# A change to a kernel

A Trainium2 kernel in Tile. Each change is traced through the code before it is run; then its result is given, and at the end why.

## The inputs

From the reference program:

~~~python
D_MODEL = 1024
BATCH = 1
SEQ = 128
DEPTH = 2
DEC_BATCH = 1
DEC_SEQ = 512
PAST_LEN = 128
F32 = jnp.float32
GRID_W = 64
N_MOD = 9
D_FF = 2816
NORM_EPS = 1e-6
HEAD_NORM_EPS = 1e-5
RWKV_LN_EPS = 64e-5
ROPE_BASE = 10000.0
W_A = 512
H_A = 4
DK_A = W_A // H_A
DV_A = W_A // H_A
CHUNK_A = 64
W_B = 512
NB_B = 8
BS_B = W_B // NB_B
CONV_B = 4
CONV_PAD_LEFT = 2
LRU_C = 8.0
W_C = 512
GS_C = 16
G_C = W_C // GS_C
N_C = 64
W_D = 512
HD_D = 64
H_D = W_D // HD_D
R_W = 64
R_A = 64
R_G = 128
IN_EVEN = 4 * W_A + 2 * W_B
IN_ODD = W_C + 4 * W_D
MIX_OUT = W_A + W_B
kernel_name = 'bidir_hybrid_flow_step'
_first_inputs = setup_inputs
_narrow_inputs = setup_inputs
~~~

The reference program's inputs, by name, type and shape:

~~~text
x_prompt: float32 [1, 128, 1024]
x_sample: float32 [1, 512, 1024]
state_l0_ret: float32 [1, 2, 4, 128, 128]
state_l0_lru: float32 [1, 2, 512]
state_l1_s5: float32 [1, 2, 2, 32, 64]
state_l1_rwkv: float32 [1, 2, 8, 64, 64]
c: float32 [1, 1024]
c_ctx: float32 [1024]
mod_w: float32 [2, 1024, 9216]
mod_b: float32 [2, 9216]
norm_g: float32 [2, 3, 1024]
ffn1_w13: float32 [2, 1024, 5632]
ffn1_w2: float32 [2, 2816, 1024]
ffn2_w13: float32 [2, 1024, 5632]
ffn2_w2: float32 [2, 2816, 1024]
final_norm: float32 [1024]
l0_w_in: float32 [1024, 3072]
l0_w_out: float32 [1024, 1024]
l0_ret_decay: float32 [2, 4]
l0_conv_w: float32 [4, 512]
l0_conv_b: float32 [512]
l0_lru_lam: float32 [2, 512]
l0_lru_wa: float32 [2, 8, 64, 64]
l0_lru_ba: float32 [2, 512]
l0_lru_wx: float32 [2, 8, 64, 64]
l0_lru_bx: float32 [2, 512]
l1_w_in: float32 [1024, 2560]
l1_w_out: float32 [1024, 1024]
l1_s5_a_re: float32 [2, 32, 64]
l1_s5_a_im: float32 [2, 32, 64]
l1_s5_log_dt: float32 [2, 32]
l1_s5_b_re: float32 [2, 32, 64, 16]
l1_s5_b_im: float32 [2, 32, 64, 16]
l1_s5_c_re: float32 [2, 32, 16, 64]
l1_s5_c_im: float32 [2, 32, 16, 64]
l1_s5_d: float32 [512]
l1_glu_w: float32 [512, 512]
l1_glu_b: float32 [512]
l1_rw_mu: float32 [6, 512]
l1_rw_w0: float32 [2, 512]
l1_rw_w1: float32 [2, 512, 64]
l1_rw_w2: float32 [2, 64, 512]
l1_rw_a0: float32 [2, 512]
l1_rw_a1: float32 [2, 512, 64]
l1_rw_a2: float32 [2, 64, 512]
l1_rw_g1: float32 [512, 128]
l1_rw_g2: float32 [128, 512]
l1_rw_kk: float32 [512]
l1_rw_ka: float32 [512]
l1_rw_rk: float32 [512]
l1_ln_w: float32 [512]
l1_ln_b: float32 [512]
~~~

## The kernel

This version passes the check below. Parts that the changes do not touch are left out, as marked.

~~~python
import math
from contextlib import ExitStack
import numpy as np
import concourse.bass as bass
import concourse.tile as tile
from concourse import mybir
F32 = mybir.dt.float32
F32R = mybir.dt.float32r
F16 = mybir.dt.float16
I32 = mybir.dt.int32
AF = mybir.ActivationFunctionType
ALU = mybir.AluOpType
PSUM = bass.MemoryType.PSUM
DRAM = bass.MemoryType.DRAM
P = 128
D = 1024
KT = D // P
LS = 512
LP = 128
T = LS + LP
HALF = T // 2
DFF = 2816
NF = DFF // P
GROUPS = [7, 7, 6]
GL = 2
SEVEN = {(0, 2): 12, (1, 2): 5}
RAWS = 5
PIECES = 8
SEGS = ((0, LS), (LS, T))
HCOLS = (((0, HALF, 0),), ((0, LS - HALF, 0), (LS - HALF, HALF, 1)))
EPS = 1e-6
def _vec_layout():
    off, n = {}, 0
    for name, cols in (
        ("norm_g", 48), ("mod_b", 144), ("final_norm", 8), ("c", 8), ("c_ctx", 8),
        ("l0_conv_w", 16), ("l0_conv_b", 4), ("l0_lru_lam", 8), ("l0_ret_decay", 8),
        ("l0_lru_ba", 8), ("l0_lru_bx", 8), ("state_l0_lru", 8),
        ("l1_glu_b", 4), ("l1_rw_mu", 24), ("l1_rw_w0", 8), ("l1_rw_a0", 8), ("l1_rw_kk", 4),
        ("l1_rw_ka", 4), ("l1_rw_rk", 4), ("l1_ln_w", 4), ("l1_ln_b", 4),
    ):
        off[name] = n
        n += cols
    return off, n
VOFF, VCOLS = _vec_layout()
def pack(x):
    f = np.ascontiguousarray
    def fm(a):
        a = np.asarray(a)
        n = a.shape[-1] // P
        return np.moveaxis(a.reshape(a.shape[:-1] + (n, P)), -1, 0).reshape(P, -1)
# ... lines 51 to 67 left out
    def out_w(n, w, order):
        w = w.reshape(KT, P, 4, 256)[order]
        out[n + "a"] = f(w[:6].transpose(2, 1, 0, 3)).reshape(4, P, 6 * 256)
        out[n + "b"] = f(w[6:].transpose(1, 2, 0, 3)).reshape(P, 2048)
# ... lines 72 to 83 left out
    def lora_in(a):
        return np.moveaxis(a, 0, 1).reshape(4, P, P) if a.ndim == 3 else a.reshape(4, P, P)
# ... lines 86 to 92 left out
    def modes(a):
        a = np.asarray(a)
        r = a.shape[3:]
        a = a.reshape((2, 4, 4, 2, 64) + r)
        a = np.moveaxis(a, (3, 4, 1, 0, 2), (0, 1, 2, 3, 4))
        return a.reshape((P, 32) + r)
# ... lines 99 to 112 left out
def _consts1():
# ... lines 114 to 116 left out
    def lev(b):
        m = ((s // (2 * b) == t // (2 * b)) & (s // b % 2 == 0) & (t // b % 2 == 1)).astype(np.float32)
        m2 = ((s // (2 * b) == t // (2 * b)) & (s // b % 2 == 1) & (t // b % 2 == 0)).astype(np.float32)
        return [m, m2]
    u1, l1 = lev(1)
    parts = (("t1", [(l1 - eq) / 256, (u1 - eq) / 256]), ("lv", [(m - eq) / 256 for m in lev(1)]),
             ("ly", [np.tile((lev(b)[d] - eq).reshape(P, 32 // b, 2, b)[:, :, 1 - d].reshape(P, 32), (1, 2)) / 256
# ... lines 124 to 135 left out
def _qperm():
    p = np.arange(P)
    half, axis, fr = p // 64, p // 32 % 2, p % 32
    return axis * 64 + half * 32 + fr
QPERM = _qperm()
QINV = np.argsort(QPERM)
# ... lines 142 to 162 left out
OUTS = [("y", (KT, P, T)), ("ret", (2, 4, P, P)), ("lru", (P, 8)), ("s5", (P, 64)), ("rwkv", (4, P, P))]
def unpack(r):
    y = np.ascontiguousarray(r["y"].reshape(D, T).T)
    ret = r["ret"][:, :, QINV][None]
    lru = r["lru"].reshape(P, 2, 4).transpose(1, 2, 0).reshape(1, 2, 512)
    s5 = r["s5"].reshape(2, 64, 2, 4, 2, 4).transpose(4, 2, 3, 5, 0, 1).reshape(1, 2, 2, 32, 64)
    rwkv = r["rwkv"].reshape(4, 2, 64, 2, 64).transpose(3, 0, 1, 4, 2).reshape(1, 2, 8, 64, 64)
    f = np.ascontiguousarray
    return tuple(f(a) for a in (y[None, LS:], y[None, :LS], ret, lru, s5, rwkv))
def build(nc, tc, I, O):
    ctx = ExitStack()
    with ctx:
        _build(nc, tc, I, O, ctx)
def _build(nc, tc, I, O, ctx):
    ec = ctx.enter_context
    uid = [0]
    def nm(s):
        uid[0] += 1
        return f"{s}_{uid[0]}"
    cst = ec(tc.tile_pool(name="cst", bufs=1))
    sm = ec(tc.tile_pool(name="sm", bufs=2))
    sp = ec(tc.tile_pool(name="sp", bufs=42))
    psp = ec(tc.tile_pool(name="psp", bufs=4, space=PSUM))
    psa = ec(tc.tile_pool(name="psa", bufs=2, space=PSUM))
    psm = ec(tc.tile_pool(name="psm", bufs=2, space=PSUM))
    dram = ec(tc.tile_pool(name="dram", bufs=1, space=DRAM))
    W = {}
    def open_pool(key, name):
        st = ExitStack()
        W[key] = st.enter_context(tc.tile_pool(name=nm(name), bufs=2, side="right", reuse_waits="tile"))
        W[key + "_st"] = st
    def close_pool(key):
        if key in W:
            W.pop(key + "_st").close()
            del W[key]
    open_pool("wp", "wp")
    def slot(dt=F32):
        return sp.tile([P, T], dt, tag="s", name=nm("s"))
    def tmp():
        return sm.tile([P, HALF], F32, tag="t", name=nm("t"), bufs=8)
    def bank(pool, cols, tag):
        return pool.tile([P, cols], F32, tag=tag, name=nm(tag))
    ACT, DVE, PL, PE = nc.scalar, nc.vector, nc.gpsimd, nc.tensor
    def hs_(h):
        return slice(h * HALF, (h + 1) * HALF)
    vec = cst.tile([P, VCOLS], F32, name="vec")
    nc.sync.dma_start(vec, I["vec"])
    def vcol(name, i=0, n=1):
        o = VOFF[name] + i
        return vec[:, o:o + n]
    W["cen"] = cst.tile([P, P], F32, name="cen")
    ones = cst.tile([P, P], F32, name="ones")
    DVE.memset(ones, 1.0)
    ident = cst.tile([P, P], F32, name="ident")
# ... lines 217 to 219 left out
    warm = cst.tile([P, 1], F32, name="warm")
    zero = cst.tile([P, 1], F32, name="zero")
    warmed = []
    epsn = cst.tile([P, 1], F32, name="epsn")
    DVE.memset(epsn, EPS)
    x = [None] * KT
    def load_x(src):
        for d in range(KT):
            x[d] = slot()
            nc.sync.dma_start(x[d], src[d])
    cT = cst.tile([P, KT, 32], F32, name="cT")
# ... lines 231 to 234 left out
    def open_mw():
        open_pool("mw", "mw")
        sel = W["sel"] = W["mw"].tile([P, 2, 32], F32, name=nm("sel"), tag="sel", bufs=1)
        DVE.memset(sel, 0.0)
        for s in range(2):
            DVE.memset(sel[:, s, s:s + 1], 1.0)
    def mod_weight(l, j, k):
        w = W["mw" if "mw" in W else "wp"].tile([P, D], F32, tag="mw", name=nm("mw"), bufs=6 if "mw" in W else 2)
        nc.sync.dma_start(w, I["mod_w"][l, k * P:(k + 1) * P, j * D:(j + 1) * D])
        return w
    def first_mods(q):
        m2 = [cst.tile([P, KT, 2], F32, name=f"mod0_{j}") for j in range(2)] if q == 0 else [modT[0, j] for j in range(2)]
        ps = bank(psm, 256, "m")
        for k in range(KT):
            w = W["mw"].tile([P, 2, 512], F32, tag="mw", name=nm("mw"), bufs=6)
# ... lines 250 to 266 left out
    def mod_steps(l, j):
        acc = [W["mw"].tile([P, D], F32, tag=f"ma{s}", name=nm("ma"), bufs=1) for s in range(2)]
# ... lines 269 to 282 left out
    def mod_end(l, j, ps):
        m = cst.tile([P, KT, 2], F32, name=f"mod{l}_{j}")
# ... lines 285 to 295 left out
    def gate(l, i):
        m = modT[l, 3 * i + 2]
        if i == 1:
            return m
        s = cst.tile([P, KT, 2], F32, name=f"hg{l}_{i}")
        DVE.tensor_scalar_mul(s, m, 0.5)
        return s
    def load_piece(src):
        raw = W["wp"].tile([P, 512], F32, tag="raw", name=nm("raw"), bufs=RAWS)
        n = math.prod(src.shape[1:])
        r = raw[:, :n]
        nc.sync.dma_start(r.rearrange("p (d n) -> p d n", d=src.shape[1]) if len(src.shape) == 3 else r, src)
        return r
    def split_piece(raw, eng=None):
        n = raw.shape[1]
        hi, lo = (W["wp"].tile([P, 512], F32R, tag=t, name=nm(t), bufs=PIECES)[:, :n] for t in ("whi", "wlo"))
        ACT.copy(hi, raw)
        (eng or DVE).tensor_sub(lo, raw, hi.bitcast(F32))
        return hi, lo
    def weight(src, cols=2048, eng=None):
        ws = [split_piece(load_piece(src[:, o:min(o + 512, cols)]), eng) for o in range(0, cols, 512)]
        return lambda o, n=P: [t[:, o % 512:o % 512 + n] for t in ws[o // 512]]
    def load_in_slots(src):
        raws = [slot() for _ in range(4)]
        for i, t in enumerate(raws):
            nc.sync.dma_start(t[:, :512], src[:, i * 512:i * 512 + 512])
        return raws
    def weight_in_slots(raws, quarters=False):
        ws = [None] * 4
        for i in (0, 2, 1, 3) if quarters else range(4):
            raw, hi, lo = raws[i], slot(F32R), slot(F32R)
            ACT.copy(hi[:, :512], raw[:, :512])
            PL.tensor_sub(lo[:, :512], raw[:, :512], hi[:, :512].bitcast(F32))
            ws[i] = hi, lo
        if quarters:
            return lambda k, o: [t[:, k % 4 * P:k % 4 * P + P] for t in ws[o // P * 2 + k // 4]]
        return lambda k, o: [t[:, k % 2 * 256 + o:k % 2 * 256 + o + P] for t in ws[k // 2]]
    def part(w):
        return lambda k, o: w(k * 256 + o)
    def part13(w):
        return lambda k, o: w(o * KT + k * P)
    def split(src, hi, lo, eng=None):
        (DVE.tensor_copy if eng is DVE else ACT.copy)(hi, src)
        DVE.tensor_sub(lo, src, hi.bitcast(F32))
    def split_slot(src, scale=None):
        hi, lo = slot(F32R), slot(F32R)
        if scale is None:
            split(src, hi, lo)
        else:
            ACT.mul(hi, src, scale)
            DVE.scalar_tensor_tensor(lo, src, scale, hi.bitcast(F32), ALU.mult, ALU.subtract)
        return hi, lo
    def mm3(ps, whi, wlo, xhi, xlo, start, stop, **kw):
        PE.matmul(ps, whi, xhi, start=start, stop=False, **kw)
        PE.matmul(ps, whi, xlo, start=False, stop=False, **kw)
        PE.matmul(ps, wlo, xhi, start=False, stop=stop, **kw)
    ON_DVE = ((1, 1, 1, 0, 1, 1, 1, 0), (1, 0, 1, 0, 1, 0, 1, 0))
    class Norm:
        def __init__(self, l=None, i=None):
            self.acc, self.r = slot(), slot()
            self.final = l is None
            self.hs, self.ls = [], []
            self.l, self.i = l, i
            self.seven = SEVEN.get((l, i), 2 * NF)
        def modulate(self, k0=0, k1=KT):
            l, i = self.l, self.i
            self.shift = modT[l, 3 * i]
            if k0 == 0:
                self.scale = cst.tile([P, KT, 2], F32, name=f"ns{l}_{i}")
            g = vcol("norm_g", l * 24 + i * KT + k0, k1 - k0)
            DVE.scalar_tensor_tensor(self.scale[:, k0:k1, :], modT[l, 3 * i + 1][:, k0:k1, :], 1.0,
                                     g.unsqueeze(2).to_broadcast([P, k1 - k0, 2]), ALU.add, ALU.mult)
        def sq(self, d, h):
            c = hs_(h)
            if d == 0:
                ACT.activation(self.acc[:, c], x[d][:, c], AF.Square)
            else:
                t = tmp()
                ACT.activation(t, x[d][:, c], AF.Square)
                DVE.tensor_add(self.acc[:, c], self.acc[:, c], t)
        def stat(self, h):
            c, r = hs_(h), self.r
            ps = bank(psm, HALF, "m")
            PE.matmul(ps, ones, self.acc[:, c], start=True, stop=True)
            v, y, t = tmp(), tmp(), tmp()
            DVE.tensor_scalar(v, ps, -0.5 / D, -0.5 * EPS, ALU.mult, ALU.add)
            if h == 0 and warmed:
                ACT.activation(y, v, AF.Abs_reciprocal_sqrt, scale=-2.0, bias=zero)
            else:
                ACT.activation(y, v, AF.Abs_reciprocal_sqrt, scale=-2.0)
            DVE.tensor_mul(t, y, y)
            DVE.tensor_mul(t, t, v)
            DVE.scalar_tensor_tensor(r[:, c], t, 1.5, y, ALU.add, ALU.mult)
        def apply(self, h, ks=range(KT)):
            c, r = hs_(h), self.r
            for k in ks:
                if self.final:
                    if h == 0:
                        self.hs.append(slot())
                        PL.tensor_mul(self.hs[k][:, c], x[k][:, c], r[:, c])
                        continue
                    if k >= 4:
                        self.finish(k)
                    o = self.hs[k][:, c]
                    DVE.scalar_tensor_tensor(o, x[k][:, c], vcol("final_norm", k), r[:, c], ALU.mult, ALU.mult)
                    nc.sync.dma_start(O["y"][k][:, c], o)
                    continue
                if h == 0:
                    self.hs.append(slot(F32R))
                    self.ls.append(slot(F32R))
                if ON_DVE[h][k]:
                    t = tmp()
                    for a, b, s in HCOLS[h]:
                        DVE.scalar_tensor_tensor(
                            t[:, a:b], x[k][:, c][:, a:b], self.scale[:, k, s:s + 1],
                            r[:, c][:, a:b], ALU.mult, ALU.mult)
                    for a, b, s in HCOLS[h]:
                        hi, lo = self.hs[k][:, c][:, a:b], self.ls[k][:, c][:, a:b]
                        ACT.activation(hi, t[:, a:b], AF.Identity, bias=self.shift[:, k, s:s + 1])
                        DVE.scalar_tensor_tensor(lo, t[:, a:b], self.shift[:, k, s:s + 1], hi.bitcast(F32),
                                                 ALU.add, ALU.subtract)
                    continue
                xr, hf = tmp(), tmp()
                (PL if k % 2 else DVE).tensor_mul(xr, x[k][:, c], r[:, c])
                for a, b, s in HCOLS[h]:
                    ACT.activation(hf[:, a:b], xr[:, a:b], AF.Identity,
                                   bias=self.shift[:, k, s:s + 1], scale=self.scale[:, k, s:s + 1])
                split(hf, self.hs[k][:, c], self.ls[k][:, c], DVE if k % 4 == 2 else ACT)
        def quarters(self):
            open_pool("xt", "xt")
            h0, h1 = hs_(0), hs_(1)
            def new(n, dt):
                return W["xt"].tile([P, T], dt, tag="x", name=nm(n), bufs=18)
            self.T = []
            for k in range(4):
                ab = a, b = new("xa", F32), new("xb", F32)
                for t, i in zip(ab, (k, 4 + k)):
                    DVE.tensor_add(t, self.hs[i].bitcast(F32), self.ls[i].bitcast(F32))
                DVE.tensor_sub(a[:, h0], a[:, h1], a[:, h0])
                DVE.tensor_sub(a[:, h1], b[:, h1], a[:, h1])
                DVE.tensor_sub(b[:, h1], b[:, h1], a[:, h0])
                DVE.tensor_sub(b[:, h0], b[:, h0], b[:, h1])
                for t in ab:
                    hi, lo = new("th", F32R), new("tl", F32R)
                    split(t, hi, lo)
                    self.T.append((hi, lo))
                yield
        def right(self, q, k):
            src, h = {"11": (0, 0), "21": (1, 0), "22": (1, 1), "1": (2, 0), "3": (2, 1), "4": (3, 0), "2": (3, 1)}[q]
            hi, lo = (self.hs[4 * src + k], self.ls[4 * src + k]) if src < 2 else self.T[2 * k + src - 2]
            return hi[:, hs_(h)], lo[:, hs_(h)]
        def finish(self, k):
            o = self.hs[k][:, hs_(0)]
            ACT.mul(o, o, vcol("final_norm", k))
            nc.sync.dma_start(O["y"][k][:, hs_(0)], o)
    def add_res(d, h, ps, g):
        c0 = h * HALF
        for a, b, s in HCOLS[h]:
            DVE.scalar_tensor_tensor(x[d][:, c0 + a:c0 + b], ps[:, a:b], g[:, d, s:s + 1],
                                     x[d][:, c0 + a:c0 + b], ALU.mult, ALU.add)
    def last_pass(w, hl, g, nxt):
        for h in range(2):
            c = hs_(h)
            for d in range(KT):
                ps = bank(psa, HALF, "acc") if d % 2 else bank(psp, HALF, "gu")
                for i in range(2):
                    mm3(ps, *w(2 * (d // 2) + i, d % 2 * P), hl[i][0][:, c], hl[i][1][:, c], i == 0, i == 1)
                add_res(d, h, ps, g)
                if nxt is not None:
                    nxt.sq(d, h)
                    if h == 0 and d == 6:
                        ACT.activation(warm, x[d][:, :1], AF.Abs_reciprocal_sqrt, scale=0.0, bias=epsn)
                        DVE.tensor_scalar_mul(zero, warm, 0.0)
                        warmed.append(1)
                    if h == 1 and d == 1:
                        nxt.stat(0)
                        nxt.apply(0)
        if nxt is not None:
            if nxt.final:
                for k in range(4):
                    nxt.finish(k)
            nxt.stat(1)
    def ffn(l, which, n, gt, mk_next):
        hs, ls = n.hs, n.ls
        f0, quarters = 0, []
        def up7(src, g):
            a11, a21, a22, a12 = (load_piece(src[:, o:o + 512]) for o in (0, 1024, 1536, 512))
            def new():
                return W["xt"].tile([P, 512], F32, tag="sum", name=nm("sum"), bufs=4)
            s1, s2, s4 = new(), new(), new()
            A = {}
            A["11"] = split_piece(a11)
            DVE.tensor_add(s1, a21, a22)
            DVE.tensor_sub(s2, s1, a11)
            A["s2"] = split_piece(s2)
            DVE.tensor_sub(a21, a11, a21)
            A["s3"] = split_piece(a21)
            A["s1"] = split_piece(s1)
            A["12"] = split_piece(a12)
            A["22"] = split_piece(a22)
            DVE.tensor_sub(s4, a12, s2)
            A["s4"] = split_piece(s4)
            def prod(ps, left, right, start):
                for k in range(4):
                    o = slice(k * P, k * P + P)
                    mm3(ps, A[left][0][:, o], A[left][1][:, o], *n.right(right, k), start and k == 0, k == 3,
                        skip_group_check=True)
            pa, pb, pc, pd = bank(psp, HALF, "gu"), bank(psm, HALF, "m"), bank(psp, HALF, "gu"), bank(psp, HALF, "gu")
            prod(pa, "11", "11", True)
            prod(pb, "s2", "2", True)
            u2, u3 = tmp(), tmp()
            ACT.copy(u2, pa)
            DVE.tensor_add(u2, u2, pb)
            prod(pc, "s3", "3", True)
            DVE.tensor_add(u3, u2, pc)
            prod(pd, "s1", "1", True)
            DVE.tensor_add(u3, u3, pd)
            prod(pa, "12", "21", False)
            sg = tmp()
            ACT.activation(sg, pa, AF.Silu)
            prod(pc, "22", "4", False)
            t0 = tmp()
            DVE.tensor_add(t0, u2, pc)
            DVE.tensor_mul(t0, sg, t0)
            split(t0, g[0][:, hs_(0)], g[1][:, hs_(0)])
            prod(pd, "s4", "22", False)
            DVE.tensor_add(u2, u2, pd)
            ACT.activation(u2, u2, AF.Silu)
            DVE.tensor_mul(u3, u2, u3)
            split(u3, g[0][:, hs_(1)], g[1][:, hs_(1)])
        for G in GROUPS + [GL]:
            hl = []
            def up(w, g, h, together):
                c = hs_(h)
                pg, pu = bank(psp, HALF, "gu"), bank(psp, HALF, "gu")
                todo = [(ps, o, k) for ps, o in ((pg, 0), (pu, P)) for k in range(KT)]
                if together:
                    todo.sort(key=lambda q: q[2])
                for ps, o, k in todo:
                    mm3(ps, *w(k, o), hs[k][:, c], ls[k][:, c], k == 0, k == KT - 1)
                sg, gf = tmp(), tmp()
                ACT.activation(sg, pg, AF.Silu)
                DVE.tensor_mul(gf, sg, pu)
                split(gf, g[0][:, c], g[1][:, c])
            f = f0
            while f < f0 + G:
                src = I[f"w13_{which}"][l]
                if f == n.seven - 3:
                    if l == 0:
                        end_prep()
                    quarters.append(n.quarters())
                if quarters:
                    next(quarters[0], None)
                    next(quarters[0], None)
                if f >= n.seven:
                    hl.append((slot(F32R), slot(F32R)))
                    up7(src[f], hl[-1])
                    f += 1
                    extra()
                    extra_prep()
                    continue
                if f == 0 and (l, which) == (0, 1):
                    ws = [n.w0]
                elif f == 0:
                    ws = [n.w0, part13(weight(src[1], eng=PL))]
                else:
                    ws = [part13(weight(src[f], eng=PL if f < 2 else DVE))]
                gs = [(slot(F32R), slot(F32R)) for _ in ws]
                for h in range(2):
                    for w, g in zip(ws, gs):
                        up(w, g, h, f == 0 and w is n.w0)
                    if f == 0 and h == 0:
                        n.apply(1)
                hl.extend(gs)
                f += len(ws)
                for _ in ws:
                    extra()
                    extra_prep()
            if f0 + G + GL == NF:
                finish_mods()
                nxt = mk_next(load=True)
            if f0 + G == NF:
                if quarters:
                    close_pool("xt")
                src = I[f"w2_{which}"][l, :, :, f0 * 256:].rearrange("d p n -> p d n")
                ws = [split_piece(load_piece(src[:, d:d + 1, :])) for d in range(4)]
                nxt = nxt()
                last_pass(lambda k, o: [t[:, k % 2 * 256 + o:k % 2 * 256 + o + P] for t in ws[k // 2]], hl, gt(), nxt)
                return nxt
            for dp in range(D // 256):
                extra()
                w = weight(I[f"w2_{which}"][l, dp, :, f0 * 256:(f0 + G) * 256], G * 256)
                for e in range(2):
                    for h in range(2):
                        c = hs_(h)
                        ps = bank(psa, HALF, "acc")
                        for i in range(G):
                            mm3(ps, *w(i * 256 + e * P), hl[i][0][:, c], hl[i][1][:, c], i == 0, i == G - 1)
                        add_res(2 * dp + e, h, ps, gt())
            f0 += G
    def lazy_gate(l, i):
        got = []
        def get():
            if not got:
                got.append(gate(l, i))
            return got[0]
        return get
    xs = [dram.tile([P, T], F32, name=f"xs{d}") for d in range(KT)]
    def spill_x():
        for d in range(KT):
            nc.sync.dma_start(xs[d], x[d])
    def proj(w, e, h, hs, ls, pool, tag):
        c = hs_(h)
        ps = bank(pool, HALF, tag)
        for k in range(KT):
            mm3(ps, *w(k, e * P), hs[k][:, c], ls[k][:, c], k == 0, k == KT - 1)
        return ps, c
# ... lines 613 to 629 left out
    def out_last(hl, name, g, nxt, w=None):
        w = w or part(weight(I[name + "b"]))
        nxt = nxt()
        last_pass(w, hl, g, nxt)
        return nxt
# ... lines 635 to 664 left out
    def params0():
        lsg = cst.tile([P, 16], F32, name="lsg0")
        o = VOFF["l0_lru_lam"]
        log_sigmoid(lsg, vec[:, o:o + 16], 16)
        c4 = L0["c4"] = cst.tile([P, 8], F32, name="c4")
        DVE.tensor_scalar_mul(c4, lsg[:, 0:8], 4.0)
        L0["lg"] = lsg[:, 8:16]
        hb = L0["hb"] = cst.tile([P, 16], F32, name="hb")
        o = VOFF["l0_lru_ba"]
        DVE.tensor_scalar_mul(hb, vec[:, o:o + 16], 0.5)
    def mix0(n, mk_next):
# ... lines 676 to 678 left out
        mc = mst.enter_context(tc.tile_pool(name="mc0", bufs=1))
        c0 = mc.tile([P, 2818], F32, name="c0")
        nc.sync.dma_start(c0, I["c0"])
        s0 = mc.tile([P, 1024], F32, name="s0")
        nc.sync.dma_start(s0, I["ret_s0"])
        def C(n):
            o, w = C0[n]
            return c0[:, o:o + w]
# ... lines 687 to 693 left out
                def cw(j):
                    return vcol("l0_conv_w", j * 4 + t)
# ... lines 696 to 703 left out
        lru = cst.tile([P, 8], F32, name="lru")
# ... lines 705 to 707 left out
        def lru_gates(tp, d):
            if not gws:
                for i in range(2):
                    g = mc.tile([P, 1024], F32, name=f"gw{i}")
# ... lines 712 to 749 left out
        def qk_proj(i, tp, out):
            sc = 1.0 if i else P ** -0.5
            w = part(weight(I["w_in0"][2 * i + tp]))
            for e in range(2):
# ... lines 754 to 766 left out
                out.append(t)
        q, k, vt = [], [], []
        qk_proj(0, 0, q)
        lru_gates(0, 0)
# ... lines 771 to 780 left out
        for b in range(5):
# ... lines 782 to 786 left out
            ACT.copy(v[:, :512], ps)
            vt.append(v)
        cen = W["cen"]
        DVE.tensor_scalar_add(cen, ident, -1.0 / P)
        epsh = cst.tile([P, 1], F32, name="epsh")
        DVE.memset(epsh, 1e-5)
        kd = cst.tile([P, 8], F32, name="kd")
        for d, n_ in ((0, "kf"), (1, "kb")):
            ACT.activation(kd[:, 4 * d:4 * d + 4], lg[:, 4 * d:4 * d + 4], AF.Exp, scale=C(n_))
        def ret_head(hd):
            lf, lb = lg[:, hd:hd + 1], lg[:, 4 + hd:5 + hd]
            dt = mc.tile([P, 7 * P], F32, tag="dt", name=nm("dt"), bufs=1)
            d0 = mc.tile([P, P], F32, tag="d0", name=nm("d0"), bufs=1)
# ... lines 800 to 822 left out
            for jb in range(4):
                PE.matmul(po, vt[jb][:, vs], pr[jb][:, :LS], start=(jb == 0), stop=False)
            PE.matmul(po, s0[:, hd * P:(hd + 1) * P], qf[:, :LS], start=False, stop=False)
            PE.matmul(po, s0[:, (4 + hd) * P:(5 + hd) * P], qb[:, :LS], start=False, stop=True)
            PE.matmul(pp, vt[4][:, vs], pr[0][:, LS:], start=True, stop=True)
            of = slot()
            ACT.copy(of[:, :LS], po)
# ... lines 830 to 832 left out
            kt = mc.tile([P, P], F32, tag="kt", name=nm("kt"), bufs=1)
            ACT.copy(kt, pk)
            for d in range(2):
                vd = mc.tile([P, P], F32, tag="vd", name=nm("vd"), bufs=2)
                DVE.tensor_scalar_mul(vd, vt[4][:, vs], kd[:, 4 * d + hd:4 * d + hd + 1])
                pf = bank(psm, P, "m")
                PE.matmul(pf, kt, vd, start=True, stop=True)
                sf = mc.tile([P, P], F32, tag="sf", name=nm("sf"), bufs=2)
                ACT.copy(sf, pf)
# ... lines 842 to 853 left out
        def gated(i, tp, fn, dst):
            w = part(weight(I["w_in0"][i + tp]))
            for e in range(2):
                y = dst[2 * tp + e]
                for h in range(2):
                    ps, cs = proj(w, e, h, hs, ls, psp, "gu")
                    t = tmp()
                    ACT.activation(t, ps, fn)
                    DVE.tensor_mul(y[:, cs], y[:, cs], t)
# ... lines 863 to 875 left out
    def s5_params():
        nonlocal s5t
        s5t = s5st.enter_context(tc.tile_pool(name="s5t", bufs=1))
        def t(n, c=32, tag=None):
            return s5t.tile([P, c], F32, name=nm(f"s5_{n}"), tag=tag or f"s5_{n}")
        prm = cst.tile([P, 160], F32, name="s5prm")
        nc.sync.dma_start(prm, I["s5p"])
        are, aim, ldt = prm[:, 0:32], prm[:, 32:64], prm[:, 64:96]
        MAGIC = 12582912.0
        def exp_acc(dst, src, tag):
# ... lines 886 to 896 left out
            ni = s5t.tile([P, 32], I32, name=f"s5_{tag}i")
# ... lines 898 to 904 left out
        rho = cst.tile([P, 32], F32, name="s5rho")
# ... lines 906 to 920 left out
        PI = 3.1415925
# ... lines 922 to 946 left out
        a8 = cst.tile([P, 64], F32, name="s5a8")
        DVE.tensor_mul(a8[:, 0:32], rho, cs[:, 32:64])
        DVE.tensor_mul(a8[:, 32:64], rho, sn[:, 32:64])
        dd = s5t.tile([P, 128], F32, name="s5dd")
        nc.sync.dma_start(dd, I["s5d"])
        S5.update(prm=prm, rho=rho, a8=a8, ar=ar, ai=ai, fr=fr, fi=fi, cs=cs, sn=sn, dd=dd,
                  binj=[dram.tile([P, 1024], F32, name=f"dbinj{i}") for i in range(8)],
                  ca=[dram.tile([P, 1024], F32, name=f"dca{i}") for i in range(8)],
                  e=[dram.tile([P, 640], F32, name=f"de{i}") for i in range(8)],
                  tz=[dram.tile([P, T + 384], F32, name=f"dtz{i}") for i in range(4)],
                  us=[dram.tile([P, T], F32, name=f"dus{i}") for i in range(4)],
                  ys=[dram.tile([P, T], F32, name=f"dys{i}") for i in range(4)])
    def bc3(a, n):
        return a.unsqueeze(2).to_broadcast([a.shape[0], a.shape[1], n])
    def s5_prep(ft, d):
        hf = ft * 2 + d
        qs = slice(hf * 4, hf * 4 + 4)
        bcr = s5t.tile([P, 4, 4, 16], F32, name=nm("bcr"), tag="bcr")
        nc.sync.dma_start(bcr, I["s5bc"][hf].rearrange("p (q k s) -> p q k s", q=4, k=4))
        def pair(v, n=32):
            return S5[v][:, qs].unsqueeze(2).to_broadcast([P, 4, n])
        p1 = s5t.tile([P, 4, 2, 16], F32, name=nm("p1"), tag="p1")
        p2 = s5t.tile([P, 4, 2, 16], F32, name=nm("p2"), tag="p2")
        def f2(a):
            return a.rearrange("p q r s -> p q (r s)")
        bb = s5t.tile([P, 4, 2, 32], F32, name=nm("bb"), tag="bb")
# ... lines 973 to 977 left out
        bp = s5t.tile([P, 4, 2, 8, 16], F32, name=nm("bp"), tag="bp")
# ... lines 979 to 986 left out
        for i in range(2):
# ... lines 988 to 991 left out
            bt = s5t.tile([P, 512], F32, name=nm("bt"), tag="bt")
            ACT.copy(bt, ps)
            nc.sync.dma_start(S5["binj"][hf][:, i * 512:(i + 1) * 512], bt)
        ca = s5t.tile([P, 4, 2, 9, 16], F32, name=nm("ca"), tag="ca")
# ... lines 996 to 1017 left out
        if d == 0:
            kp = s5t.tile([P, 2, 15, 16], F32, name=nm("kp"), tag="kp")
# ... lines 1020 to 1033 left out
        e = s5t.tile([P, 4, 2, 64], F32, name=nm("e"), tag="e")
        DVE.memset(e[:, :, 0, 0:1], 1.0)
        DVE.memset(e[:, :, 1, 0:1], 0.0)
        e1 = s5t.tile([P, 4, 2, 32], F32, name=nm("e1"), tag="e1")
        e2 = s5t.tile([P, 4, 2, 32], F32, name=nm("e2"), tag="e2")
# ... lines 1039 to 1048 left out
        eo = s5t.tile([P, 4, 2, 80], F32, name=nm("eo"), tag="bt")
# ... lines 1050 to 1056 left out
    def s5_main(ft, us, mp, zs):
# ... lines 1058 to 1063 left out
        for d in range(2):
            hf = ft * 2 + d
            bi, ca = (mp.tile([P, 4, 2, P], F32, name=nm(n_), tag=n_, bufs=4) for n_ in ("bi", "cam"))
# ... lines 1067 to 1092 left out
            def v(a, k=0):
                return a[:, k * 320:(k + 1) * 320].rearrange("p (q b) -> p q b", q=4)
# ... lines 1095 to 1129 left out
        for q in range(4):
            def out(gi, lhs, rhs, start, stop, r0):
                for c in range(2):
                    PE.matmul(pss[gi][64 * c:64 * c + 64, q * 80:(q + 1) * 80], lhs[:, 64 * c:64 * c + 64], rhs,
                              start=start, stop=stop, tile_position=(r0, 64 * c))
# ... lines 1135 to 1137 left out
            for d in range(2):
                for r in range(2):
                    for gi in range(2):
                        rows = slice(64 * gi, 64 * gi + 64)
                        k = r * 320 + q * 80
                        out(gi, cas[d][rows, q, r, :], hh[d][rows, k:k + 80], False, d == 1 and r == 1, 64 * gi)
        yield
        for gi in range(2):
# ... lines 1146 to 1157 left out
    KAPPA = math.exp(-0.5)
    def mix1(n, mk_next):
        hs, ls = n.hs, n.ls
        spill_x()
        def vd(name, n):
            return cst.tile([P, n], F32, name=nm(name))
# ... lines 1164 to 1188 left out
        def shift_sum(zt):
            s_ = slot()
            DVE.tensor_add(s_[:, 1:T - 1], zt[:, 0:T - 2], zt[:, 2:T])
            DVE.tensor_copy(s_[:, 0:LS + 1:LS], zt[:, 1:LS + 2:LS])
            DVE.tensor_copy(s_[:, LS - 1:T:LP], zt[:, LS - 2:T - 1:LP])
            return s_
        def step(q):
            while q:
                if next(q[0], q) is not q:
                    return
                q.pop(0)
        kt, rt, vt = [], [], []
        def mixed(i, j, out):
            w = part(weight(I["w_in1"][i], eng=PL))
            for e in range(2):
                z = slot()
                for h in range(2):
                    ps, cs = proj(w, e, h, hs, ls, psp, "gu")
                    ACT.copy(z[:, cs], ps)
                    yield
                t = 2 * ((i - 2) % 2) + e
                s_ = shift_sum(z)
                ACT.mul(z, z, omu[:, 4 * j + t:4 * j + t + 1])
                DVE.scalar_tensor_tensor(z, s_, hmu[:, 4 * j + t:4 * j + t + 1], z, ALU.mult, ALU.add)
                out.append(z)
        bo = cst.tile([P, P], F32, name="bo")
# ... lines 1215 to 1219 left out
        lw = lst.enter_context(tc.tile_pool(name="lora", bufs=1))
        lw2 = lw.tile([P, 3, 512], F32, name="lw2")
        nc.sync.dma_start(lw2, I["lw2"].rearrange("p (a m) -> p a m", a=3))
        xin = [[], [], []]
        lw1s = [slot() for _ in range(3)]
        for j in range(3):
            nc.sync.dma_start(lw1s[j][:, :512], I["lw1"][:, j * 512:(j + 1) * 512])
        for t, z in enumerate(first_two(n, I["w_in1"][9])):
            s_ = shift_sum(z)
            DVE.scalar_tensor_tensor(s_, s_, 0.5, z, ALU.mult, ALU.subtract)
            for j in range(3):
                o = slot()
                DVE.scalar_tensor_tensor(o, s_, vcol("l1_rw_mu", 12 + 4 * j + t), z, ALU.mult, ALU.add)
                xin[j].append(o)
        ut = pair_proj(0) + pair_proj(1)
        hid = []
        def hidden():
            for j in range(3):
                lw1, o = lw1s.pop(0), slot()
                for h in range(2):
                    c = hs_(h)
                    ps = bank(psm, HALF, "m")
                    for k in range(4):
                        PE.matmul(ps, lw1[:, k * P:(k + 1) * P], xin[j][k][:, c], start=(k == 0), stop=(k == 3))
                    if j == 1:
                        ACT.copy(o[:, c], ps)
                    else:
                        ACT.activation(o[:, c], ps, AF.Tanh, scale=1.0 if j == 0 else 0.5)
                    yield
                if j == 2:
                    PL.tensor_scalar(o, o, 0.5, 0.5, ALU.mult, ALU.add)
                hid.append(o)
            del xin[:]
        class Pair:
            pass
        pairs_ = []
        for p in range(4):
            m = Pair()
            m.p, m.ready = p, False
            pairs_.append(m)
        def rsqrt(v):
            y, t = tmp(), tmp()
            ACT.activation(y, v, AF.Abs_reciprocal_sqrt, scale=-2.0)
            PL.tensor_mul(t, y, y)
            PL.tensor_mul(t, t, v)
            return y, t
        def keys_of(m):
            kk = m.kk = slot()
            ACT.mul(kk, kt[m.p], vcol("l1_rw_kk", m.p))
            for h in range(2):
                c = hs_(h)
                sq = tmp()
                ACT.activation(sq, kk[:, c], AF.Square)
                ps = bank(psm, HALF, "m")
                PE.matmul(ps, bo, sq, start=True, stop=True)
                DVE.tensor_scalar(sq, ps, 1e-24, -0.5, ALU.max, ALU.mult)
                y, t = rsqrt(sq)
                yield
                DVE.tensor_mul(kk[:, c], kk[:, c], y)
                DVE.scalar_tensor_tensor(kk[:, c], t, 1.5, kk[:, c], ALU.add, ALU.mult)
                yield
        rmask = slot()
        DVE.memset(rmask, 1.0)
        DVE.memset(rmask[:, 0:T:64], 0.0)
        rows = (slice(0, 64), slice(64, 128))
        def prep(m):
            p, kk = m.p, m.kk
            m.ZR, m.B, m.K = {}, {}, {}
            m.wcs = cst.tile([P, 10, 2], F32, name=nm("wcs"))
            sgs, as_ = [], []
            for j, dsts in enumerate((sgs, as_)):
                dsts.extend((slot(), slot()))
                for h in range(2):
                    c = hs_(h)
                    ps = [bank(psp, HALF, "gu") for _ in range(2)]
                    for d in range(2):
                        PE.matmul(ps[d], lw2[rows[d], j, p * P:(p + 1) * P], hid[j][rows[d], c], start=True,
                                  stop=True, tile_position=(64 * d, 0))
                    for d in range(2):
                        ACT.activation(dsts[d][:, c], ps[d], AF.Tanh, scale=0.5,
                                       bias=hwa[:, 8 * j + d * 4 + p:8 * j + d * 4 + p + 1])
                    yield
            for d in range(2):
                sg, a = sgs[d], as_[d]
                w, iw = slot(), sg
                zr = [slot().rearrange("p (c q t) -> p c q t", c=5, q=2) for _ in range(2)]
                st = slice(None) if d == 0 else slice(None, None, -1)
                DVE.tensor_scalar_add(sg, sg, 1.0)
                DVE.tensor_tensor_scan(sg[:, st], rmask, sg[:, st], 0.0, ALU.mult, ALU.add)
                ACT.activation(w, sg, AF.Exp, scale=-0.5 * KAPPA)
                ACT.activation(iw, sg, AF.Exp, scale=0.5 * KAPPA)
                m.ZR[d], m.B[d], m.K[d] = zr, w, iw
                yield
                kv, wv, rv = (q.rearrange("p (c i) -> p c i", i=64) for q in (kk, w, rt[p]))
                i0, sl, sh = (0, slice(1, 64), slice(0, 63)) if d == 0 else (63, slice(0, 63), slice(1, 64))
                for f in range(2):
                    c = slice(5 * f, 5 * f + 5)
                    z, r = zr[f][:, :, 0, :], zr[f][:, :, 1, :]
                    DVE.tensor_mul(z[:, :, sl], kv[:, c, sl], wv[:, c, sh])
                    DVE.tensor_copy(z[:, :, i0:i0 + 1], kv[:, c, i0:i0 + 1])
                    DVE.tensor_mul(r, rv[:, c, :], wv[:, c, :])
                    yield
                if d == 0:
                    DVE.tensor_copy(m.wcs[:, :, d], wv[:, :, 63])
                else:
                    DVE.tensor_copy(m.wcs[:, 0:8, d], wv[:, 7::-1, 0])
                    DVE.tensor_copy(m.wcs[:, 8:10, d], wv[:, 9:7:-1, 0])
                DVE.scalar_tensor_tensor(w, a, 1.0, kk, ALU.add, ALU.mult)
                DVE.scalar_tensor_tensor(w, w, -0.5, iw, ALU.mult, ALU.mult)
                yield
                ACT.activation(a, a, AF.Identity, bias=oka[:, p:p + 1], scale=hka[:, p:p + 1])
                PL.tensor_mul(a, a, kt[p])
                DVE.tensor_mul(iw, a, iw)
                if d == 0:
                    m.bon = a
                else:
                    PL.tensor_add(m.bon, m.bon, a)
                yield
            DVE.scalar_tensor_tensor(m.bon, m.bon, vcol("l1_rw_rk", p), rt[p], ALU.mult, ALU.mult)
            rt[p] = kt[p] = None
            m.ready = True
            yield
        mst2, mst = ExitStack(), ExitStack()
        mp5 = mst2.enter_context(tc.tile_pool(name="s5f", bufs=1, reuse_waits="tile"))
        S5["fin"] = mp5.tile([P, 64], F32, name="s5fin")
        S5["wl"] = mp5.tile([P, 64], F32, name="s5wl")
        mp6 = mst.enter_context(tc.tile_pool(name="s5m", bufs=1, reuse_waits="tile"))
        main = [s5_main(ft, ut, mp6, zt) for ft in range(4)]
        for _ in hidden():
            pass
        side = [mixed(4, 1, kt), mixed(2, 0, rt), mixed(6, 2, vt), mixed(5, 1, kt), mixed(3, 0, rt), mixed(7, 2, vt),
                keys_of(pairs_[0]), prep(pairs_[0]), keys_of(pairs_[1])]
        live = []
        while main or live:
            if main and (not live or live[-1][1] >= 5):
                live.append([main.pop(0), 0])
            for q in list(live):
                q[1] += 1
                if next(q[0], q) is q:
                    live.remove(q)
            step(side)
        hgb = vd("hgb", 4)
        DVE.tensor_scalar_mul(hgb, vcol("l1_glu_b", 0, 4), 0.5)
        gw = [slot() for _ in range(4)]
        for k in range(4):
            nc.sync.dma_start(gw[k][:, :512], I["glu_w"][:, k * 512:(k + 1) * 512])
        yc, yd = [], {}
        def glu(t):
            o = slot()
            for h in range(2):
                c = hs_(h)
                ps = bank(psp, HALF, "gu")
                for k in range(4):
                    PE.matmul(ps, gw[k][:, t * P:(t + 1) * P], zt[k][:, c], start=(k == 0), stop=(k == 3))
                ACT.activation(o[:, c], ps, AF.Tanh, scale=0.5, bias=hgb[:, t:t + 1])
                yield
            DVE.scalar_tensor_tensor(o, o, 1.0, zt[t], ALU.add, ALU.mult)
            yc.append(o)
        def s5_end():
            fin, wl = S5["fin"], S5["wl"]
            a8 = S5["a8"]
            sf, q1, q2 = (mp5.tile([P, 64], F32, name=n_) for n_ in ("s5f", "s5q1", "s5q2"))
            for o in (0, 32):
                DVE.tensor_mul(q1[:, o:o + 32], fin[:, o:o + 32], a8[:, 0:32])
                DVE.tensor_mul(q2[:, o:o + 32], fin[:, o:o + 32], a8[:, 32:64])
            DVE.tensor_add(sf, q1, wl)
            DVE.tensor_sub(sf[:, 0:32], sf[:, 0:32], q2[:, 32:64])
            DVE.tensor_add(sf[:, 32:64], sf[:, 32:64], q2[:, 0:32])
            nc.sync.dma_start(O["s5"], sf)
        while side:
            step(side)
        s5_end()
        mst.close()
        close_pool("wp")
        mst = ExitStack()
        mp = mst.enter_context(tc.tile_pool(name="mc1", bufs=1, side="right", reuse_waits="tile"))
        h0 = C1["g"][0]
        c1 = mp.tile([P, NC1 - h0], F32, name="c1")
        nc.sync.dma_start(c1, I["c1"][:, h0:])
        c1h = mp.tile([P, h0], F16, name="c1h")
        for o in range(0, h0, T):
            w = min(T, h0 - o)
            stage = slot()
            nc.sync.dma_start(stage[:, :w], I["c1"][:, o:o + w])
            DVE.tensor_copy(c1h[:, o:o + w], stage[:, :w])
        def C(n):
            o, w = C1[n]
            return c1[:, o - h0:o - h0 + w] if o >= h0 else c1h[:, o:o + w]
        cen = W["cen"]
        DVE.scalar_tensor_tensor(cen, bo, -1.0 / 64, ident, ALU.mult, ALU.add)
        e256, id16 = (mp.tile([P, 64], F16, name=n_) for n_ in ("e256", "id16"))
        DVE.tensor_scalar_mul(e256, C("i64"), 4.0)
        DVE.tensor_scalar_mul(id16, C("i64"), 1.0 / 64)
        NS = 3
        mats = [[mp.tile([P, 256], F16, name=f"mt{e}{q}") for q in range(2)] for e in range(NS)]
        invs = [mp.tile([P, 2, 320], F16, name=f"in{e}") for e in range(NS)]
        ys = [mp.tile([P, 320], F16, name=f"ys{i}") for i in range(5)]
        for q in ys:
            DVE.tensor_copy(q[:, :256].rearrange("p (u t) -> p u t", u=4), id16.unsqueeze(1).to_broadcast([P, 4, 64]))
        gm = C("g").rearrange("p (d q t) -> p d q t", d=2, q=2)
        def chunk(i, d):
            if d == 0:
                return i
            return 7 - i if i < 8 else 17 - i
        def cs(c):
            return slice(c * 64, c * 64 + 64)
        def mm2(out, *terms):
            for i, (lhs, rhs) in enumerate(terms):
                for h in range(2):
                    PE.matmul(out(rows[h]), lhs(rows[h], h), rhs(rows[h], h), start=i == 0, stop=i == len(terms) - 1,
                              tile_position=(64 * h, 64 * h))
        def at(ap, i):
            return lambda r, h=0: ap[r, i * 64:i * 64 + 64]
        def eye(r, h):
            return ident[r, 64 * h:64 * h + 64]
        def values(m):
            m.V = mp.tile([P, T], F32, name=nm("V"), tag="V", bufs=2)
            for f in range(2):
                pv = bank(psp, HALF, "gu")
                for c in range(5):
                    mm2(at(pv, c), (at(vt[m.p], 5 * f + c), eye))
                ACT.copy(m.V[:, f * HALF:(f + 1) * HALF], pv)
        def pre(m, j, t, e):
            mn, lo = mats[e]
            TB = invs[e]
            T_, TT = TB[:, 0, :], TB[:, 1, :]
            i0 = 8 if j == 0 else 2 * (j - 1)
            un = [(d, chunk(i0 + s, d)) for s in range(2) for d in range(2)]
            def both(mask):
                return mask.unsqueeze(1).to_broadcast([P, 2, 2, mask.shape[-1]])
            def by_step(ap):
                return ap.rearrange("p (s d t) -> p s d t", s=2, d=2)
            def by_dir(ap):
                return ap.rearrange("p (d q t) -> p d q t", d=2, q=2)
            def four(ap):
                return ap.rearrange("p (u t) -> p u t", u=4)
            def four_bc(e):
                return e.unsqueeze(1).to_broadcast([P, 4, 64])
            def f16(n):
                return mp.tile([P, 256], F16, name=nm(n), tag=n, bufs=2)
            def mask(n):
                mk = C(n).rearrange("p (d t) -> p d t", d=2)
                return mk.unsqueeze(2).to_broadcast([P, 2, 2, 64])
            def units(out, *terms):
                for v in range(4):
                    mm2(at(out, v), *[(at(lhs, v ^ 2), at(rhs, v)) for lhs, rhs in terms])
            def cols(ap, b):
                return ap[..., :2 * (128 + b)].rearrange("p q (d x) -> p q d x", d=2)[..., :128].rearrange(
                    "p q d (k e c) -> p q d k e c", e=2, c=b)[:, :, :, :, 0, :]
            def dense(ap, b, q=1):
                return ap.rearrange("p (q d k c) -> p q d k c", q=q, d=2, c=b)
            def half(out, lhs, rhs, b):
                for v in range(4):
                    mm2(lambda r: out[r, v * 32:v * 32 + 32].rearrange("p (k c) -> p k c", c=b),
                        (at(lhs, v ^ 2),
                         lambda r, h: rhs[r, v * 64:v * 64 + 64].rearrange("p (k e c) -> p e k c", e=2, c=b)[:, v // 2]))
            def keys():
                tb = bank(psp, 512, "gu")
                for u, (d, c) in enumerate(un):
                    for q, src in ((0, m.B), (1, m.K)):
                        mm2(at(tb, 2 * u + q), (at(src[d], c), eye))
                t["bk"] = mp.tile([P, 512], F32, name=nm("bk"), tag="bk", bufs=3)
                ACT.copy(t["bk"], tb)
            def outs():
                ps = bank(psp, 256, "gu")
                for u, (d, c) in enumerate(un):
                    mm2(at(ps, u), (at(m.B[d], c), zr(m, d, c, 1, 2)))
                t["mm"] = mp.tile([P, 256], F32, name=nm("mm"), tag="mm", bufs=3)
                DVE.tensor_mul(by_step(t["mm"]), by_step(ps), both(gm[:, :, 1, :]))
            def keyed():
                s3 = bank(psp, 512, "gu")
                for u, (d, c) in enumerate(un):
                    mm2(lambda r: s3[r, u * P:u * P + P], (at(m.K[d], c), zr(m, d, c, 0, 2)))
                t["Q"] = mp.tile([P, 512], F32, name=nm("Q"), tag="Q", bufs=3)
                DVE.tensor_mul(by_step(t["Q"]), by_step(s3), both(C("g").rearrange("p (d t) -> p d t", d=2)))
# ... lines 1495 to 1497 left out
            am = mp.tile([P, 256], F32, name=nm("am"), tag="am", bufs=2)
# ... lines 1499 to 1531 left out
            f1 = mp.tile([P, 256], F32, name=nm("f1"), tag="f1", bufs=2)
# ... lines 1533 to 1544 left out
            t["F"] = mp.tile([P, 256], F32, name=nm("F"), tag="F", bufs=3)
            DVE.scalar_tensor_tensor(t["F"], ps, 1.0 / 1024, f1, ALU.mult, ALU.add)
            yield
        def zr(m, d, c, a, b):
            return lambda r, h: m.ZR[d][c // 5][r, c % 5, a:b, :].rearrange("p q t -> p (q t)")
        def chain(m, i, t, s, S, last):
# ... lines 1551 to 1556 left out
            w1 = mp.tile([P, P], F32, name=nm("w1"), tag="w1", bufs=2)
# ... lines 1558 to 1562 left out
            U = mp.tile([P, P], F32, name=nm("U"), tag="U", bufs=3)
            ACT.copy(U, ps)
            yield
            if not last:
# ... lines 1567 to 1570 left out
                m.S = mp.tile([P, P], F32, name=nm("S"), tag="S", bufs=4)
# ... lines 1572 to 1579 left out
        def finish(m):
# ... lines 1581 to 1583 left out
            for h in range(2):
# ... lines 1585 to 1601 left out
                PE.matmul(pb, bo, m.bon[:, c], start=True, stop=True)
                DVE.tensor_mul(bb, pb, vt[p][:, c])
                ACT.activation(o[:, c], o[:, c], AF.Identity, bias=vcol("l1_ln_b", p), scale=vcol("l1_ln_w", p))
                DVE.tensor_add(o[:, c], o[:, c], bb)
# ... lines 1606 to 1630 left out
        tiles = {}
        def steps(b):
            p, j = divmod(b, 5)
            m, t = pairs_[p], tiles.pop(b)
            if j == 0:
                m.S = None
                m.yy = mp.tile([P, 2, 10, 64], F32, name=nm("yy"), tag="yy", bufs=2)
# ... lines 1638 to 1640 left out
            for s in range(2):
                yield from chain(m, i + s, t, s, m.S, j == 4 and s == 1)
            if j == 0:
                nc.sync.dma_start(O["rwkv"][p], m.S)
            if j == 4:
                if p == 0:
                    side.extend((finish(m), keys_of(pairs_[3]), prep(pairs_[3])))
                else:
                    side.append(finish(m))
                if p == 2:
                    outq.append(first_out())
        outq = []
        side = [glu(t) for t in range(4)]
        side.append(prep(pairs_[1]))
        side.extend((keys_of(pairs_[2]), prep(pairs_[2])))
        pend, live, line = list(range(20)), [], []
        while pend or live or line:
            if pend and len(live) < NS and (not live or live[-1][1] >= 5):
                b = pend.pop(0)
                p, j = divmod(b, 5)
                while not pairs_[p].ready:
                    step(side)
                m = pairs_[p]
                if j == 0:
                    values(m)
                    m.S0 = mp.tile([P, P], F32, name=nm("S0"), tag="S0", bufs=2)
                    nc.sync.dma_start(m.S0, I["rwkv_s0"][p])
                tiles[b] = {}
                live.append([pre(pairs_[p], j, tiles[b], b % NS), 0, b])
            for _ in range(2):
                step(line)
            for q in list(live):
                q[1] += 1
                if next(q[0], q) is q:
                    live.remove(q)
                    line.append(steps(q[2]))
            step(side)
            if len(live) <= 1 and not pend:
                step(outq)
        while side or outq:
            step(side)
            step(outq)
        nxt = mk_next(load=True)
# ... lines 1684 to 1694 left out
    def mod_step():
        if live_mod:
            if next(live_mod[0], 1) == 1:
                live_mod.pop()
                return False
        elif mods and mods[0] < until[0]:
            live_mod.append(mod_steps(*mods.pop(0)))
            next(live_mod[0])
        else:
            return False
        return True
    def finish_mods():
        while live_mod or mods and mods[0] < until[0]:
            mod_step()
    until = [None]
    nextra = [0]
    def extra():
        nextra[0] += 1
        if nextra[0] <= 2:
            return
        if nextra[0] == 12:
            params0()
        for _ in range(3 if phase[0] == 0 else 2):
            mod_step()
    def extra_prep():
        if pend and phase[0] > 0:
            nprep[0] += 1
            if nprep[0] > 1:
                pend.pop(0)()
    nprep = [0]
    def end_prep():
        while pend:
            pend.pop(0)()
        s5st.close()
# ... lines 1729 to 1735 left out
        def make(norm=True):
            w0 = weight_in_slots(raws, i > 0)
            if not norm:
                return w0
            n = Norm(l, 2 * (i - 1) if i else 1)
            n.modulate()
            n.w0 = w0
            return n
# ... lines 1744 to 1760 left out
    for i, st in enumerate(stages):
# ... lines 1762 to 1767 left out
        def mk_next(ns=ns, load=True):
            return norm_for(ns)
        if st[0] == "f":
            w = int(st[2])
            until[0] = due[st]
            if st == "f11":
                end_prep()
            if "mw" not in W and mods and st != "f02":
                open_mw()
            cur = ffn(l, w, cur, lazy_gate(l, 2 * (w - 1)), mk_next)
# ... lines 1778 to 1784 left out
def kernel(**inputs):
    import concourse.bacc as bacc
    from concourse.bass_utils import run_bass_kernel_spmd
    arrays = pack({k: np.asarray(v) for k, v in inputs.items()})
    nc = bacc.Bacc("TRN2", target_bir_lowering=False, num_devices=1, dynamic_dma_scratch_size=2048)
    I = {k: nc.dram_tensor(k, v.shape, F32, kind="ExternalInput").ap() for k, v in arrays.items()}
    O = {k: nc.dram_tensor(k, s, F32, kind="ExternalOutput").ap() for k, s in OUTS}
    with tile.TileContext(nc) as tc:
        build(nc, tc, I, O)
    r = run_bass_kernel_spmd(nc, [arrays], core_ids=[0]).results[0]
    return unpack(r)
~~~

## The check

Each version is built for the chip and then run in the instruction-level simulator with its race detector on. The run must end, and the outputs must be finite and agree with the reference within bounds. A version can fail by a data race, a semaphore race, a deadlock, NaN or inf, wrong values, a read of memory that it has not written, or a refusal by the build. The simulator fills memory that was never written with NaN and refuses most reads of bytes that still belong to an earlier tile. Tile gives a tile its slot at its first write; tiles of one tag take their slots in the order in which the code first writes them, while other ready work may be reordered; a deadlock over slots is found when the kernel is built.

## Change 1, to the kernel above

~~~diff
--- before.py
+++ after.py
@@ -1347,8 +1347,8 @@
         main = [s5_main(ft, ut, mp6, zt) for ft in range(4)]
         for _ in hidden():
             pass
-        side = [mixed(4, 1, kt), mixed(2, 0, rt), mixed(6, 2, vt), mixed(5, 1, kt), mixed(3, 0, rt), mixed(7, 2, vt),
-                keys_of(pairs_[0]), prep(pairs_[0]), keys_of(pairs_[1])]
+        side = [mixed(4, 1, kt), mixed(2, 0, rt), mixed(6, 2, vt), keys_of(pairs_[0]), prep(pairs_[0]),
+                mixed(5, 1, kt), mixed(3, 0, rt), mixed(7, 2, vt), keys_of(pairs_[1])]
         live = []
         while main or live:
             if main and (not live or live[-1][1] >= 5):
~~~

### Trace

1. The only hunk reorders the `side` list in `mix1`. `keys_of(pairs_[0])` and `prep(pairs_[0])` move ahead of `mixed(5, 1, kt)`, `mixed(3, 0, rt)` and `mixed(7, 2, vt)`; `keys_of(pairs_[1])` stays last. It touches the order of first writes to tag "s" (pool `sp`, 42 slots) and PSUM tag "gu". No shape or operand changes.

2. Do the moved generators find their inputs? `mixed(4, 1, kt)` gives `t = 2 * ((4 - 2) % 2) + e` = 0, 1 and appends kt[0], kt[1]. `mixed(2, 0, rt)` and `mixed(6, 2, vt)` do likewise. `step` drains q[0] before moving on, so kt[0] and rt[0] exist when `keys_of` and `prep` start. `m.kk` is set by `keys_of` and read at the first `next` of `prep`. `hid` is complete, because `for _ in hidden(): pass` runs first. These closures hold.

3. Does `rt[p] = kt[p] = None` shift indices? It replaces element 0 and keeps length 2. The later `mixed(5, ...)` appends indices 2 and 3, with `t` = 2, 3 for the coefficient columns. `keys_of(pairs_[1])` reads kt[1], which is intact. No wrong operand arises.

4. PSUM: `proj` takes one "gu" bank and `ACT.copy(z[:, cs], ps)` empties it. `prep` takes two "gu" banks and both are read by Tanh. `psp` has four. The order changes but each bank is drained by its own generator; no cycle shows here.

5. Slots: how long do `hs` and `ls` live? `mixed` calls `proj(w, e, h, hs, ls, psp, "gu")`, which reads all eight hi and eight lo tiles. The last such reads are in `mixed(7, 2, vt)`, e=1, h=1. That is 16 slots held until then. Formerly `prep(pairs_[0])` first wrote its tiles after this point; now it writes them before.

6. Count what `prep` leaves. Two `sgs`, two `as_`; per direction one `w` and two `zr`, so six more; with `kk`, eleven at the peak. At its end these survive for later chunks: ZR 2 x 2 = 4, B = `w` 2, K = `iw`, which is `sg`, 2, and bon = `as_[0]` 1. Nine stay. `as_[1]`, `kk`, kt[0] and rt[0] are finished.

7. Other live slots. `hid` holds 3: hid[0] and hid[1] are read by every later `prep`; hid[2] is made for a later reader that lies in left-out code. `rmask` holds 1, read by the scan of every later `prep`. `zt` is read by `glu` as `zt[k][:, c]` after `mst.close()`, so it is likely not in mp6; its allocation in `s5_main` is left out, but a [P, T] fp32 result that outlives that pool fits four `slot()` tiles. `ut` is four more while `s5_main` runs, also in part unseen.

8. Are all zt made by then? The side list needs 12 steps for three mixed calls, 4 for keys, 15 for prep, then 12 more. The main loop takes one side step per trip and the remainder is drained by `while side: step(side)`, after all four `s5_main` have ended. If the main loop is instead longer, `ut` is partly live in place of missing zt, so the sum is no smaller in kind.

9. Middle trip, inside `prep(pairs_[0])`: 16 (hs, ls) + 3 + 1 + 4 (zt) + 6 (kt, rt, vt, two each) + 11 = 41 of 42, before any leftover `ut`. That barely fits.

10. Last trip, `mixed(7, 2, vt)` with e=1: 16 + 3 + 1 + 4 = 24. Prep residue 9 gives 33. kt[1], rt[1], vt[0], vt[1] give 37. kt[2], kt[3], rt[2], rt[3], vt[2] give 42. Now `z = slot()` is first written by `ACT.copy(z[:, cs], ps)` at h=0 and needs the 43rd slot. What could free one? hs and ls wait for the h=1 `proj`, whose reads come later in PE order. The prep residue waits for `pre`/`chain`, after these steps. zt waits for `glu`, later too. Nothing earlier releases a slot.

11. Compare the old order at that same point: 24 + kt 4, rt 4, vt 4 = 36, with `s_` 37; even with some `ut` left it fits. `prep` then finds 16 freed slots. So the count agrees with the passing code and only the new order overflows.

12. Can other ready work be reordered to help? Tiles of one tag are first written in code order, so the h=1 `proj` can run ahead of the z write only through the two "gu" banks, yet z's copy still needs a slot. If PE ran h=1 early into another bank, hs would be released and z could proceed. At `vt[2]`, however, the need is the same: 41 live with z, `s_` is the 42nd, and e=1 then meets 43. At e=1 the escape depends on the h=1 `proj` getting a free "gu" bank; more slots held in left-out code may close it.

13. Weighing: indices, data and PSUM order hold. The ranked fault is slot exhaustion in tag "s", 43 wanted against 42 while `hs`/`ls` are pinned, which the build would report as a deadlock. The uncertainty is the hidden allocation of `zt` and `ut`.

Verdict before the run: it deadlocks (chance of passing: 21 in 100).

### Result

The version deadlocked.

~~~text
DeadlockException: Deadlock detected!
Tile s_3766_22102 (needed by I-22103, InstTensorTensor from kernel.py::1191) is waiting for a slot of tag 's' of pool 'sp' (bufs=42); all of that tag's slots are held by s_3414_19817, s_3415_19818, s_3417_19823, s_3418_19824, s_3420_19829, s_3421_19830, s_3423_19835, s_3424_19836, s_3427_19843, s_3428_19844, s_3430_19849, s_3431_19850, s_3433_19855, s_3434_19856, s_3436_19861, s_3437_19862, s_3556_20622, s_3557_20633, s_3560_20646, s_3563_20659, s_3595_20810, s_3630_21040, s_3652_21237, s_3669_21350, s_3687_21572, s_3708_21667, s_3709_21668, s_3721_21804, s_3725_21812, s_3733_21858, s_3734_218 [cut]
Tile gu_3788_22251 (needed by I-22252, InstMatmult from kernel.py::349) is waiting for a slot of tag 'gu' of pool 'psp' (bufs=4); all of that tag's slots are held by gu_3768_22109, gu_3769_22135, gu_3784_22192, gu_3785_22218.
If the tiles on a line above must be live at the same time, raise bufs= for their tag or give some of them another tag.
  line 1792, in kernel: with tile.TileContext(nc) as tc:
~~~

## Why change 1 failed

Another version passed the same check. Against the failing version:

~~~diff
--- before.py
+++ after.py
@@ -463,7 +463,7 @@
                 add_res(d, h, ps, g)
                 if nxt is not None:
                     nxt.sq(d, h)
-                    if h == 0 and d == 6:
+                    if h == 0 and d == 0:
                         ACT.activation(warm, x[d][:, :1], AF.Abs_reciprocal_sqrt, scale=0.0, bias=epsn)
                         DVE.tensor_scalar_mul(zero, warm, 0.0)
                         warmed.append(1)
@@ -1347,8 +1347,8 @@
         main = [s5_main(ft, ut, mp6, zt) for ft in range(4)]
         for _ in hidden():
             pass
-        side = [mixed(4, 1, kt), mixed(2, 0, rt), mixed(6, 2, vt), keys_of(pairs_[0]), prep(pairs_[0]),
-                mixed(5, 1, kt), mixed(3, 0, rt), mixed(7, 2, vt), keys_of(pairs_[1])]
+        side = [mixed(4, 1, kt), mixed(2, 0, rt), mixed(6, 2, vt), mixed(5, 1, kt), mixed(3, 0, rt), mixed(7, 2, vt),
+                keys_of(pairs_[0]), prep(pairs_[0]), keys_of(pairs_[1])]
         live = []
         while main or live:
             if main and (not live or live[-1][1] >= 5):
~~~

The edit puts `prep(pairs_[0])` before three `mixed` generators that still project from `hs` and `ls`. Those sixteen slots, the first sixteen holders in the message, stay pinned while prep's ZR, B, K and bonus tiles are added. Prep's tiles outlive prep: ZR, B and K wait for `pre` and `chain`, and the bonus tile waits for `finish`.

The waiting tile `s_3766_22102` is the `s_` written by `DVE.tensor_add(s_[:, 1:T - 1], ...)` in `shift_sum`. A `mixed` makes twelve weight names, then z, two gu and `s_` per e. That fits z 3767 with gu 3768 and 3769, the next mixed's 3784 and 3785, and 3788 at its e=1. So the waiting tile is likely e=0 of `mixed(5, 1, kt)`, and 3788 belongs to `mixed(3, 0, rt)`.

The likely cycle: `s_` finds all 42 slots held; later z tiles stand behind it in tag order, so `ACT.copy(z[:, cs], ps)` cannot empty the four gu banks; the next projection has no bank; and the projections that would release `hs` and `ls` never run.

The second printed hunk restores the order: all six `mixed` finish first, and the sixteen slots can return before prep needs them. That cures the cycle. The rule is Tile's per-tag slot order, as the check describes it; the sixteen `hs`/`ls` holders come from the message, and prep's tiles are counted from the code, since the printed list is cut.

On a chip. The build stops while the instructions are being ordered, so no program exists and nothing reaches a chip.

The trace in hindsight. Steps 5, 6 and 10 decided it: pinned `hs`/`ls` plus nine prep survivors. Step 10 put the stop at `mixed(7, 2, vt)`, e=1, z; the message names an `s_`, likely in `mixed(5, 1, kt)`, where its count gives only 39. So at least four holders were missed. The four `gw` slots, which `mix1` fills by DMA before the drain `while side: step(side)` that step 8 names, are in no step's count; they are printed code and likely make up the difference. Step 4's "no cycle shows here" is false: all four gu banks are in the deadlock, since draining them needs z slots. Step 12's "41 live with z, `s_` is the 42nd" miscounts: by step 10's terms z is the 42nd and `s_` the 43rd. Steps 7 to 11 guessed at `zt` and `ut` in left-out code. The result settles step 12's doubt that running ahead might rescue the order.

To carry over. When generators sharing one slot tag are reordered, count the long-lived outputs of the one moved forward against inputs that later generators still read, and check whether draining their PSUM banks also needs a slot of that tag.
